# A change to a kernel

A Trainium2 kernel in raw Bass. Each change is traced through the code before it is run; then its result is given, and at the end why.

## The inputs

From the reference program:

~~~python
D_MODEL = 1024
BATCH = 1
SEQ = 256
DEPTH = 1
D_MIX = 1024
HG_HEADS = 4
HG_KDIM = 128
HG_VDIM = 128
HG_WIDTH = HG_HEADS * HG_VDIM
HG_CHUNK = 64
SW_HEADS = 4
SW_HDIM = 64
SW_WIDTH = SW_HEADS * SW_HDIM
SW_PATTERNS = ((128, 1), (512, 4), (2048, 16))
SW_BLOCK = 128
RK_HEADS = 4
RK_HDIM = 64
RK_WIDTH = RK_HEADS * RK_HDIM
RK_DECAY_LORA = 64
RK_AAA_LORA = 64
RK_MV_LORA = 32
RK_GATE_LORA = 128
RK_GN_EPS = 64e-5
HG_IN = 4 * HG_WIDTH
SW_IN = 3 * SW_WIDTH
RK_IN = 3 * RK_WIDTH + RK_DECAY_LORA + RK_AAA_LORA + RK_GATE_LORA
N_IN = HG_IN + SW_IN + RK_IN
D_FF = 2816
CONV_W = 3
PLE_DIM = 256
NORM_EPS = 1e-6
MEM_LEN = 256
EPS = 1e-6
NEG_INF = -1e30
CONV_WIDTH = 512
CONV_KERNEL = 31
NSA_HEADS = 8
HEAD_DIM = 64
NSA_WIDTH = NSA_HEADS * HEAD_DIM
NSA_KV_GROUPS = 2
HEADS_PER_GROUP = NSA_HEADS // NSA_KV_GROUPS
KV_WIDTH = NSA_KV_GROUPS * HEAD_DIM
MIX_WIDTH = CONV_WIDTH + NSA_WIDTH
ROT_DIM = HEAD_DIM // 4
ROPE_THETA = 500000.0
CMP_BLOCK = 32
CMP_STRIDE = 16
def setup_inputs(seed=0):
    out = dict(first_inputs(seed))
    for name, value in second_inputs(seed + 1).items():
        if name != "x":
            out[name + "_2"] = value
    return out
def setup_inputs(seed=0):
    import zlib
    import numpy as np
    out = dict(_drawn_inputs(seed))
    spreads = {}
    factors = {'norm_mix_g': 3.71,
     'norm_ffn_g': 4.109,
     'norm_ple_g': 8.0,
     'final_norm_g': 2.787,
     'hgrn_gnorm_g': 7.196,
     'rwkv_w2': 8.0,
     'rwkv_a0': 4.623,
     'rwkv_a2': 5.119,
     'rwkv_k_k': 6.656,
     'rwkv_k_a': 4.307,
     'rwkv_ln_w': 8.0,
     'rwkv_ln_b': 8.0,
     'ffn_conv_b': 4.439,
     'mix_norm_g_2': 5.917,
     'conv_dw_b_2': 3.35,
     'conv_ln_g_2': 6.249,
     'conv_ln_b_2': 7.512,
     'cmp_pos_2': 8.0,
     'cmp_b1_2': 8.0,
     'cmp_b2_2': 8.0,
     'mem_q_norm_g_2': 8.0,
     'mem_kv_norm_g_2': 8.0,
     'peer_norm_g_2': 8.0,
     'peer_w_q_2': 4.173,
     'peer_sub_keys_2': 4.145,
     'peer_u_2': 4.582,
     'peer_v_2': 4.157,
     'final_norm_g_2': 2.823}
    for name, (base, spread) in spreads.items():
        noise = np.random.default_rng([zlib.crc32(name.encode()), seed]).standard_normal(out[name].shape)
        drawn = base * np.exp(spread * noise) if base else spread * noise
        out[name] = jnp.asarray(drawn.astype(out[name].dtype))
    for name, factor in factors.items():
        out[name] = (out[name] * factor).astype(out[name].dtype)
    return out
~~~

## The kernel

This version passes the check below. Parts that the changes do not touch are left out, as marked.

~~~python
import concourse.bass as bass
import numpy as np
from concourse import mybir
from contextlib import ExitStack
F32 = mybir.dt.float32
F32R = mybir.dt.float32r
I32 = mybir.dt.int32
U32 = mybir.dt.uint32
ALU = mybir.AluOpType
ACT = mybir.ActivationFunctionType
AX = mybir.AxisListType
P = 128
T = 256
TT = T // P
D = 1024
KD = D // P
CW = 512
UNIT = 1024
UNITS = 4
EPS = 1e-6
NEG = -1e30
# ... lines 22 to 30 left out
NSA_H, NSA_G, NSA_D = 8, 2, 64
# ... lines 32 to 40 left out
EARLY = EARLY_SELECT + EARLY_GATES
# ... lines 42 to 45 left out
STREAM = {}
# ... lines 47 to 54 left out
    plan, at = {}, 0
# ... lines 56 to 64 left out
COLS, N_COLS = columns_plan()
# ... lines 66 to 70 left out
    first = []
# ... lines 72 to 85 left out
    rows = lambda a: a.reshape(TT, P, -1).transpose(1, 0, 2).reshape(P, -1)
# ... lines 87 to 90 left out
    second = [rows(np.where(k <= q, 0.0, NEG)), rows(seen * 1.0), rows(np.where(seen, 0.0, NEG))]
# ... lines 92 to 96 left out
class Lane:
    def __init__(self, sem, chained):
        self.sem, self.chained, self.n, self.steps, self.known = sem, chained, 0, [], {}
        self.strand, self.last = "main", {"main": 0}
    def now(self):
        return (self.sem, self.last[self.strand])
    def wait(self, *needs):
        for need in needs:
            if need is None or need[1] <= 0:
                continue
            sem, value = need
            if self.known.get(id(sem), 0) < value:
                self.known[id(sem)] = value
                self.steps.append(lambda e, sem=sem, value=value: e.wait_ge(sem, value))
    def do(self, f, *needs, own=None):
        self.wait(*needs)
        if self.chained if own is None else own:
            self.wait(self.now())
        self.n += 1
        self.last[self.strand] = self.n
        self.steps.append(lambda e: f(e).then_inc(self.sem, 1))
        return self.now()
    def quiet(self, f, *needs):
        self.wait(*needs)
        self.steps.append(f)
# ... lines 122 to 124 left out
class Banks:
    def __init__(self, pairs):
        self.pairs, self.free, self.strand = pairs, [()] * (2 * len(pairs)), "main"
        self.turn = {"main": 0}
        self.range = {"main": (4, 4)}
    def take(self, n=1):
        lo, count = self.range[self.strand]
        turn = self.turn[self.strand]
        if n == 2 and turn % 2:
            turn += 1
        at = lo + turn % count
        self.turn[self.strand] = turn + n
        needs = [x for b in range(at, at + n) for x in self.free[b]]
        return at, self.pairs[at // 2][:, at % 2 * 512:(at % 2 + n) * 512], needs
    def release(self, at, n, *tokens):
        for b in range(at, at + n):
            self.free[b] = tokens
def build(nc, stream, cols, rows, consts0, consts1, consts2, x, mem, positions, small_w, cmp_w1, cmp_w2, peer_keys, p_t, out):
    ctx = ExitStack()
    with ctx:
        def sb(name, shape, dt=F32):
            return ctx.enter_context(nc.sbuf_tensor(name, shape, dt))
        def sem(name):
            return ctx.enter_context(nc.semaphore(name))
        raw = [sb(f"raw{i}", [P, UNIT]) for i in range(UNITS)]
# ... lines 150 to 152 left out
        hid_hi, hid_lo = sb("hid_hi", [P, 2, T], F32R), sb("hid_lo", [P, 2, T], F32R)
        h = sb("h", [P, TT, D])
        xn = sb("xn", [P, TT, D])
        col = sb("col", [P, N_COLS])
# ... lines 157 to 163 stand in the diff
        misc = ps_misc[:, :, :].rearrange("p b n -> p (b n)")
        banks = Banks([ps_chunk[0][:, :], ps_chunk[1][:, :], misc[:, 0:1024], misc[:, 1024:2048]])
        s_w = [sem(f"s_w{i}") for i in range(UNITS)]
        s_hi1, s_hi = sem("s_hi1"), sem("s_hi")
        s_lo1, s_lo = sem("s_lo1"), sem("s_lo")
        s_use1, s_use = sem("s_use1"), sem("s_use")
        s_ev = sem("s_ev")
        s_out = sem("s_out")
        pe = Lane(sem("s_pe"), False)
        dve = Lane(sem("s_dve"), True)
        act = Lane(sem("s_act"), True)
        pool = Lane(sem("s_pool"), True)
        sp = Lane(sem("s_sp"), False)
        work = (pe, dve, act, pool)
        def c(name, i=0, n=1):
            return col[:, COLS[name][0] + i:COLS[name][0] + i + n]
# ... lines 180 to 203 left out
        def fence():
            totals = [lane.now() for lane in work] + [(s_use, UNITS * chunk_at[0]), (s_ev, chunk_at[0])]
            for lane in work + (sp,):
                lane.wait(*totals)
            banks.free = [()] * 8
        def mm(out, lhsT, rhs, start=True, stop=True):
            return lambda e: e.matmul(out, lhsT, rhs, start=start, stop=stop, skip_group_check=True)
# ... lines 211 to 254 left out
        through = []
# ... lines 256 to 260 left out
        def load(name, dst, src, *needs):
            if name not in sent:
                sent[name] = [sem("s_load_" + name), 0]
            group = sent[name]
# ... lines 265 to 271 stand in the diff
            def put(q, u):
                src = stream[u, :, :] if isinstance(u, int) else stream[bass.ds(u, 1), :, :].rearrange("a p n -> p (a n)")
                e.dma_start(raw[q][:, :], src).then_inc(s_w[q], 16)
            for q in range(UNITS):
                put(q, q)
            with e.Fori(1, chunk_at[0]) as i:
                for q in range(UNITS):
# ... lines 279 to 285 stand in the diff
                n, end = first, first + count
                while n < end and (n == first or n % 2):
                    body(e, n % 2, n, n // 2)
# ... lines 289 to 299 left out
        def split_hi(e, q, n):
            e.wait_ge(s_w[q], n * 16 + 16)
            for part, used_up, made in ((0, s_use1, s_hi1), (1, s_use, s_hi)):
                if not isinstance(n, int) or UNITS * n + q >= 2:
                    e.wait_ge(used_up, n * UNITS + (q - 1))
                s = slice(part * CW, part * CW + CW)
                e.activation(w_hi[q % 2][:, s], raw[q][:, s], ACT.Copy).then_inc(made, 1)
        def split_lo(e, q, n, parts=(0, 1)):
            for part, high, made in [((0, s_hi1, s_lo1), (1, s_hi, s_lo))[i] for i in parts]:
                e.wait_ge(high, n * UNITS + (q + 1))
                s = slice(part * CW, part * CW + CW)
                e.tensor_tensor(w_lo[q % 2][:, s], raw[q][:, s], w_hi[q % 2][:, s].bitcast(F32),
                                ALU.subtract).then_inc(made, 1)
        halves_of_unit = ((0, s_lo1, s_use1), (1, s_lo, s_use))
        split_ahead = [1]
        def split_chunks(first, count, act_hooks=(), dve_hooks=(), more=0, ahead=2):
            begin = split_ahead[0]
            split_ahead[0] = ahead
            for lane, split, hooks in ((act, split_hi, act_hooks), (dve, split_lo, dve_hooks)):
                def body(e, n, slot, hooked, begin=1, split=split, hooks=hooks):
                    def hook(part):
                        if hooked and part < len(hooks) and hooks[part]:
                            hooks[part](e, slot, n - 1)
# ... lines 323 to 329 left out
                def run(e, body=body, split=split, hooks=hooks):
# ... lines 331 to 343 left out
                        n += 1
                    if more:
                        with e.Fori(0, more - 1) as i:
# ... lines 347 to 353 stand in the diff
                lane.steps.append(run)
            chunk_at[0] = first + count
        def product3(e, o, stationary, moving, start, stop):
            for i, (a, b) in enumerate(((0, 0), (1, 0), (0, 1))):
# ... lines 358 to 360 left out
        def room(e, n):
            if not isinstance(n, int) or n > 1:
                e.wait_ge(s_ev, n - 1)
        def multiply(name, token_major, by_k=()):
            first, count = STREAM[name]
            def made_x(e, n, k):
                if isinstance(n, int) and n == first and by_k and k % 2 == 0:
                    for sem, value in by_k[k // 2]:
                        e.wait_ge(sem, value)
            def body(e, slot, n, half):
                room(e, n)
                for q in range(UNITS):
                    w = (w_hi[q % 2], w_lo[q % 2])
                    for part, made, used_up in halves_of_unit:
                        e.wait_ge(made, n * UNITS + (q + 1))
# ... lines 376 to 394 left out
        def dense(first, count, token_major, evac, *needs):
            s_bank = (s_eva, s_ev)
            def split(u):
                act.quiet(lambda e: split_hi(e, u % UNITS, u // UNITS))
                pool.quiet(lambda e: split_lo(e, u % UNITS, u // UNITS, (0,)))
                dve.quiet(lambda e: split_lo(e, u % UNITS, u // UNITS, (1,)))
# ... lines 401 to 446 left out
        split_up_to, dense_end = [0], UNITS * STREAM["w_out"][0] + 1
        def evacuated(n, *lanes):
            while out_of_dense[0] < n:
                yield "early"
            for lane in lanes:
                lane.wait((s_ev, n), (s_eva, n))
        def copy_hook(first, dst):
            def hook(e, slot, m):
                e.wait_ge(s_use, m * UNITS + UNITS)
                at = m - first
                e.activation(dst(at) if isinstance(at, int) else dst(bass.ds(at, 1)), ps_chunk[slot][:, :],
                             ACT.Copy).then_inc(s_ev, 1)
# ... lines 459 to 480 stand in the diff
                done = pe.do(lambda e, i=i, s=s: e.transpose(ps[0:rows_out, i * P:(i + 1) * P], s, ident),
                             *needs, *free)
            tokens = evac(ps[0:rows_out, 0:len(srcs) * P], done)
            banks.release(at, banks_n, *tokens)
            return tokens
        def into_x(src, k, gain, needs):
            for i in range(src.shape[1] // T):
                piece = src[:, i * T:(i + 1) * T]
                act.do(lambda e, i=i, piece=piece: e.activation(x_hi[:, k + i, :], piece, ACT.Copy, scale=gain(k + i)),
                       *needs, own=False)
            for i in range(src.shape[1] // T):
                piece = src[:, i * T:(i + 1) * T]
                v = dve.do(lambda e, i=i, piece=piece: e.scalar_tensor_tensor(
                    out=x_lo[:, k + i, :], in0=piece, scalar=gain(k + i), in1=x_hi[:, k + i, :].bitcast(F32),
                    op0=ALU.mult, op1=ALU.subtract), act.now(), own=False)
            return (v,)
        def feature_major(src, gain, needs, k0=0, tiles=KD):
            by_k = []
            for b in range(tiles // 2):
                pieces = [src[:, t, k * P:(k + 1) * P] for k in (2 * b, 2 * b + 1) for t in range(TT)]
                by_k.append(turn(pieces, needs, lambda ps, done, b=b: into_x(ps, k0 + 2 * b, gain, [done])))
            return by_k
# ... lines 503 to 508 left out
        def softmax(products, heads, length, scale, add, mult, gate, weights, needs, stats):
# ... lines 510 to 523 left out
            if mult is None and length >= P:
                v = dve.do(lambda e: e.tensor_scalar(top, top, -1.0, None, ALU.mult))
                yield
                for hd in range(heads):
                    a = act.do(lambda e, hd=hd: e.activation(weights[:, hd, :], weights[:, hd, :], ACT.Exp,
                                                             bias=top[:, hd:hd + 1], accum_out=den[:, hd:hd + 1]),
                               v, own=False)
# ... lines 531 to 541 left out
                dve.do(lambda e: e.tensor_reduce(den, weights, AX.X, ALU.add))
            dve.do(lambda e: e.reciprocal(den, den))
            if gate is not None:
                dve.do(lambda e: e.tensor_tensor(den, den, gate, ALU.mult))
# ... lines 546 to 558 stand in the diff
        strict, inclusive, head_ones = masks[:, 7, :], masks[:, 8, :], masks[:, 9, :]
        restart = k1[:, 10 * P:10 * P + D]
        sw_held = k1[:, 10 * P + D:10 * P + D + 512].rearrange("p (t n) -> p t n", t=TT)
        sw_add = k1[:, 10 * P + D + 512:10 * P + D + 1024].rearrange("p (t n) -> p t n", t=TT)
        head_pick = k1[:, 10 * P + D + 1024:10 * P + D + 1026]
        mixed = xn
        lora = cut(2 * T)
# ... lines 566 to 579 stand in the diff
        zq, zf = Z[:, 2, :], Z[:, 3, :]
        zb = Z[:, 4, :].rearrange("p (k t) -> p k t", t=T)
        zi, zg = (Z[:, n, :].rearrange("p (t n) -> p t n", t=TT) for n in (5, 6))
# ... lines 583 to 732 left out
        def rwkv():
# ... lines 734 to 737 left out
            U, RH = picks[:, 2, :], cut(T)
# ... lines 739 to 969 left out
        def memory_tokens():
# ... lines 971 to 983 left out
            for b in range(KD // 2):
                pieces = [h[:, t, k * P:(k + 1) * P] for k in (2 * b, 2 * b + 1) for t in range(TT)]
                tokens = turn(pieces, [v, a], lambda ps, done, b=b: into_x(
# ... lines 987 to 989 left out
        kv = nc.dram_tensor("memory_kv", [4, P, UNIT], F32, kind="Internal").ap()
        s_kv = [sem(f"s_kv{slot}") for slot in range(2)]
        tokens_turned, first_chunks_read = [], []
        def dense_chunks():
# ... lines 994 to 998 left out
            for first, token_major in ((k_first, False), (v_first, True)):
                for n in (first, first + 1):
                    act.wait(*first_chunks_read, *[(s_kv[n % 2], 16)] * (n > k_first + 1))
                    yield from dense(n, 1, token_major, lambda n: Z[:, n % 2, :], *tokens_turned)
                    act.quiet(lambda e, n=n: e.dma_start(kv[n - k_first], Z[:, n % 2, :]).then_inc(s_kv[n % 2], 16),
# ... lines 1004 to 1007 left out
        weave(MIXERS_ORDER, dense=(0, 2, dense_chunks()), rwkv=(4, 4, rwkv()), hgrn=(2, 2, hgrn_and_windows()),
              memory=(0, 2, memory_tokens()))
        act.wait((s_kv[0], 32), (s_kv[1], 32))
        dve.wait((s_lo1, dense_end))
        fence()
        x_again = load("x_again", h[:, :, :], x.rearrange("(t p) n -> p t n", p=P))
        plain = lambda k: c("one")
# ... lines 1015 to 1029 stand in the diff
            def newest_tap(e, slot, m):
                i = m - first
                e.wait_ge(s_use, m * UNITS + UNITS)
                if not isinstance(i, int) or i > 1:
# ... lines 1034 to 1040 left out
            def older_taps(e, slot, m):
                i = m - first
                for lag in (1, 2):
                    for piece in range(4):
# ... lines 1045 to 1047 left out
                        if lag == 2:
                            e.wait_ge(s_sum, i * 8 + (piece + 1))
                        o = UC[:, slot, piece, lag:T]
                        e.scalar_tensor_tensor(out=o, in0=ps_chunk[slot][:, piece * T:(piece + 1) * T - lag],
                                               scalar=col[:, bass.ds(at + (2 - lag), 1)], in1=o, op0=ALU.mult,
                                               op1=ALU.add).then_inc(s_sum, 1)
                e.wait_ge(s_sum, i * 8 + 8)
                e.sem_inc(s_ev, 1)
# ... lines 1056 to 1060 left out
            s_silu, s_gl = sem("s_silu"), sem("s_gl")
            def gated(e, slot, m):
                i = m - first
                e.wait_ge(s_silu, i + 1)
                if not isinstance(i, int) or i > 1:
                    e.wait_ge(s_gl, i - 1)
                gv = GV[:, slot, :].rearrange("p (a t) -> p a t", a=2)
                e.tensor_tensor(gv, UC[:, slot, 0:2, :], UC[:, slot, 2:4, :], ALU.mult).then_inc(s_gv, 1)
                e.wait_ge(s_gv, i + 1)
                e.tensor_copy(GT_hi[:, bass.ds(i * 2, 2), :], gv).then_inc(s_gt, 1)
            def low_parts(e):
                def one(i, slot):
                    e.wait_ge(s_gt, i + 1)
                    e.tensor_tensor(GT_lo[:, bass.ds(i * 2, 2), :], GV[:, slot, :].rearrange("p (a t) -> p a t", a=2),
                                    GT_hi[:, bass.ds(i * 2, 2), :].bitcast(F32), ALU.subtract).then_inc(s_gl, 1)
# ... lines 1076 to 1085 left out
            for k in range(2):
                piece = PL[:, k * T:(k + 1) * T]
                a = act.do(lambda e, k=k, piece=piece: e.activation(hid_hi[:, k, :], piece, ACT.Copy))
                into_p = dve.do(lambda e, k=k, piece=piece: e.tensor_tensor(
# ... lines 1090 to 1096 stand in the diff
            def rows_of(e, u, x, k, out, begin, end):
                for half, made, used_up in halves_of_unit:
                    e.wait_ge(made, UNITS * first + u + 1)
                    for t in range(TT):
                        last = product3(e, out(t, half), [a[:, k, t * P:(t + 1) * P] for a in x],
                                        [w[u % 2][:, half * CW:(half + 1) * CW] for w in (w_hi, w_lo)], begin, end)
                    last.then_inc(used_up, 1)
            def proj(e):
                for k in range(2):
                    rows_of(e, k, (hid_hi, hid_lo), k, lambda t, half: ps_misc[:, 2 * t + half, :], k == 0, k == 1)
            def down(e):
                for k in range(NF):
                    if k % 2 == 0:
                        e.wait_ge(s_gl, k // 2 + 1)
                    rows_of(e, 2 + k, (GT_hi, GT_lo), k,
                            lambda t, half: ps_chunk[t][:, half * CW:(half + 1) * CW], k == 0, k == NF - 1)
            pe.steps.append(proj)
            pe.wait((s_ev, first))
            pe.steps.append(down)
            act.wait((s_use, UNITS * first + 2))
# ... lines 1117 to 1163 stand in the diff
            load("second", k2, consts2)
            load("second", pos_raw.bitcast(I32), positions)
            causal = k2[:, 0:512].rearrange("p (t n) -> p t n", t=TT)
# ... lines 1167 to 1175 stand in the diff
            for lane in (act, pe, dve):
                lane.wait(have)
            got = [(s_ev, first + 5)] * 5
# ... lines 1179 to 1186 left out
        def conv_module(Z2, got):
            pad = CONV_K - 1
            U = cut(CONV_T, T + pad)
            Y = cut(CONV_T, T)
            half = 16
            diagonals = [cut(half, P), Z2[:, 0:2, :].rearrange("p a (j n) -> p (a j) n", n=P)]
            tiles = lambda n: Z2[:, n, :].rearrange("p (k t) -> p k t", t=T)
            a = act.do(lambda e: e.activation(Z2[:, 1, :], Z2[:, 1, :], ACT.Sigmoid), got[1])
            dve.do(lambda e: e.memset(U[:, :, 0:pad], 0.0))
            made = dve.do(lambda e: e.tensor_tensor(U[:, :, pad:pad + T], tiles(0), tiles(1), ALU.mult), a, got[0])
# ... lines 1197 to 1200 left out
            for k in range(CONV_T):
# ... lines 1202 to 1214 left out
                a = act.do(lambda e, k=k, ps=ps: e.activation(Y[:, k, :], ps[:, 0:T], ACT.Identity,
                                                              bias=c("conv_dw_b_2", k)), used_up[1])
# ... lines 1217 to 1247 left out
        def nsa(Z2, got, causal, seen, seen_add, inv, pos_raw, cmpw1, cmpw2, attend):
# ... lines 1249 to 1256 left out
            GA = cut(TT, 24)
# ... lines 1258 to 1369 left out
            def tile(t, v=v):
# ... lines 1371 to 1404 left out
                for hd in range(NSA_H):
# ... lines 1406 to 1412 left out
                    for i, (a, b) in enumerate(terms):
                        done = pe.do(mm(o, a, b, i == 0, i == len(terms) - 1), act.now(), *free)
                yield
# ... lines 1416 to 1432 stand in the diff
            def tile(t):
                W, PT, stats = buffers[t]
                def products(ps, needs):
# ... lines 1436 to 1446 left out
                for hd in range(MEM_H):
                    for k in range(TT):
                        done = pe.do(mm(ps[:, hd * T:(hd + 1) * T], PT[:, k, hd * P:(hd + 1) * P],
                                        VM[:, k, hd * T:(hd + 1) * T], k == 0, k == 1), act.now(), *free)
                yield
                v = dve.do(lambda e, ps=ps: e.tensor_copy(OM[:, t, :], ps), done)
# ... lines 1453 to 1460 stand in the diff
            V16 = cut(32, 16)
            I16 = cut(32, 16)
            IU = cut(32, 16)
            C, CR = cut(16, T), cut(16, T)
            B16, PU = cut(16, 16), cut(16, 16)
            EQ = cut(2048)
            AB = cut(2, T)
# ... lines 1468 to 1476 stand in the diff
            pe.wait(have_keys)
            scored = [None] * 32
            for t in range(TT):
# ... lines 1480 to 1490 left out
            def top16(src, rest, count, values, indices, ready=None):
# ... lines 1492 to 1499 left out
                for n, step in enumerate(passes):
                    before = dve.now()
                    for i in range(count):
                        dve.do(lambda e, step=step, i=i: step(e, i), before, ready[i] if ready and n == 0 else None,
                               own=False)
# ... lines 1505 to 1508 left out
            half = lambda a, t, s: a[:, 16 * t:16 * t + 16, :].rearrange("p (h s) k -> p h s k", s=2)[:, :, s, :]
# ... lines 1510 to 1541 left out
        early = nc.dram_tensor("early_rows", [EARLY, P, T], F32, kind="Internal").ap()
        s_spill = [sem(f"s_spill{b}") for b in range(2)]
        s_gel, s_own, s_hih, s_hid = (sem(n) for n in ("s_gel", "s_own", "s_hih", "s_hid"))
# ... lines 1545 to 1674 left out
        def peer_experts():
# ... lines 1676 to 1722 left out
            def vector_early(e):
                def four(c):
                    for q in range(UNITS):
                        if not isinstance(c, int) or c * 4 + q >= 2:
                            e.wait_ge(s_use, c * 4 + (v0 + q - 1))
# ... lines 1728 to 1733 left out
            def unused(e, u):
                e.wait_ge(s_lo, u + 1)
                e.wait_ge(s_use, u)
                e.sem_inc(s_use1, 1)
                e.sem_inc(s_use, 1)
            def tensor_rest(e):
# ... lines 1740 to 1749 left out
                with e.Fori(1, rest // 2) as m:
                    for b in range(2):
                        u_row(b, m * 2 + b)
# ... lines 1753 to 1760 stand in the diff
                e.activation(gel[b], ps_chunk[b][:, 0:T], ACT.Gelu_apprx_tanh).then_inc(s_gel, 1)
# ... lines 1762 to 1768 stand in the diff
                            split(e, 2 * b + 1, m + first)
                            split(e, (2 * b + 2) % 4, m + (first + b))
                            work_on_row(e, b, m * 2 + b)
                    split(e, 0, first)
# ... lines 1773 to 1805 stand in the diff
            @block.sync
            def _(e):
                sp.emit(e)
# ... lines 1809 to 1827 left out
def lay_out(a):
# ... lines 1829 to 1831 left out
    parts = {}
# ... lines 1833 to 1847 left out
    for name, (first, count) in STREAM.items():
# ... lines 1849 to 1855 left out
    rest = peer[2 * EARLY:]
    rest[0:2 * (P - EARLY):2] = u[EARLY:]
    rest[3:2 * (P - EARLY) + 3:2] = v[EARLY:]
    cols = np.zeros((P, N_COLS), np.float32)
    def put(name, value):
        at, n = COLS[name]
        cols[:, at:at + n] = value
    tiles = lambda v: v.reshape(-1, P).T
    for name, (at, n) in COLS.items():
# ... lines 1865 to 1875 left out
    rows = np.zeros((4, D), np.float32)
    for name, (at, n) in ROWS_1.items():
        rows[0, at:at + n] = a[name].reshape(-1)
    rows[1] = a["final_norm_g"]
    rows[2, 0:64] = a["cmp_b2_2"][0, 1]
    rows[3] = a["final_norm_g_2"]
# ... lines 1882 to 1902 left out
~~~

## The check

Each version is built for the chip and then run in the instruction-level simulator with its race detector on. The run must end, and the outputs must be finite and agree with the reference within bounds. A version can fail by a data race, a semaphore race, a deadlock, NaN or inf, wrong values, a read of memory that it has not written, or a refusal by the build. The simulator fills memory that was never written with NaN and refuses most reads of bytes that still belong to an earlier tile.

## Change 1, to the kernel above

~~~diff
--- before.py
+++ after.py
@@ -157,7 +157,7 @@
         row = sb("row", [P, D])
         ident_iota = sb("ident_iota", [P, 2 * P])
         picks = sb("picks", [P, 3, T])
-        ss = sb("ss", [P, 8])
+        ss = sb("ss", [P, 20])
         ident, iota = ident_iota[:, 0:P], ident_iota[:, P:2 * P]
         ps_chunk = [ctx.enter_context(nc.psum_tensor(f"ps_chunk{i}", [P, 1024], F32)) for i in range(2)]
         ps_misc = ctx.enter_context(nc.psum_tensor("ps_misc", [P, 4, 512], F32))
@@ -265,7 +265,7 @@
             group[1] += 16
             act.quiet(lambda e: e.dma_start(dst, src).then_inc(group[0], 16), *needs)
             return tuple(group)
-        have_x = load("x", h[:, :, :], x.rearrange("(t p) n -> p t n", p=P))
+        have_x = [load(f"x{t}", h[:, t, :], x[t * P:(t + 1) * P, :]) for t in range(TT)]
         load("first", ident_iota[:, :], consts0)
         have_first = load("first", col[:, :], cols)
         def feed(e):
@@ -279,7 +279,7 @@
                     e.wait_ge(s_lo1, i * UNITS + (q + 1 - UNITS))
                     e.wait_ge(s_lo, i * UNITS + (q + 1 - UNITS))
                     put(q, i * UNITS + q)
-        sp.wait(have_x)
+        sp.wait(*have_x)
         sp.steps.append(feed)
         def over_chunks(lane, first, count, body):
             def run(e):
@@ -347,7 +347,8 @@
                             body(e, i + n, 0, False)
                     else:
                         for hook in hooks:
-                            hook(e, (n - 1) % 2, n - 1)
+                            if hook:
+                                hook(e, (n - 1) % 2, n - 1)
                         for q in range(1, ahead):
                             split(e, q, n)
                 lane.wait((s_ev, first))
@@ -459,22 +460,36 @@
             return hook
         def chunk_rows(Z):
             return lambda at: Z[:, at, :] if isinstance(at, int) else Z[:, at, :].rearrange("p a n -> p (a n)")
-        def rms(src, *needs, tiles=(None, None)):
+        PART, BIAS, ROOT, INV = 0, 4, 6, 8
+        diagonal = picks[:, 0, :].rearrange("p (t n) -> p t n", t=TT)
+        s_part, s_sum = sem("s_part"), sem("s_sum_h")
+        parts_made, sums_made = [0], [0]
+        def square(t, cols, at, *needs):
+            return act.do(lambda e: e.activation(xn[:, t, cols], h[:, t, cols], ACT.Square, accum_out=ss[:, at:at + 1]),
+                          *needs, own=False)
+        def prepare_root():
+            act.quiet(lambda e: e.activation(ss[:, 15:16], c("one"), ACT.Sqrt))
+        def inverse_root(squared, bias, *needs, scale=1.0 / D):
+            made = []
             for t in range(TT):
-                act.do(lambda e, t=t: e.activation(xn[:, t, :], src[:, t, :], ACT.Square, accum_out=ss[:, t:t + 1]),
-                       *needs, tiles[t], own=False)
-            root = act.do(lambda e: e.activation(ss[:, 2:4], ss[:, 0:2], ACT.Sqrt, scale=1.0 / D, bias=c("eps")))
-            return dve.do(lambda e: e.reciprocal(ss[:, 4:6], ss[:, 2:4]), root)
-        def rms_scale(src, *needs, tiles=(None, None)):
-            inverse = rms(src, *needs, tiles=tiles)
-            v = dve.do(lambda e: e.tensor_scalar(xn[:, 0, :], src[:, 0, :], ss[:, 4:5], None, ALU.mult), tiles[0])
-            a = act.do(lambda e: e.activation(xn[:, 1, :], src[:, 1, :], ACT.Copy, scale=ss[:, 5:6]), inverse)
-            return [v, a]
-        def rms_gain(src, dst, gain_ready, *needs):
-            rms(src, *needs)
-            return [dve.do(lambda e, t=t: e.scalar_tensor_tensor(
-                out=dst[:, t, :], in0=src[:, t, :], scalar=ss[:, 4 + t:5 + t], in1=row[:, :], op0=ALU.mult,
-                op1=ALU.mult), gain_ready) for t in range(TT)]
+                root = act.do(lambda e, t=t: e.activation(ss[:, ROOT + t:ROOT + t + 1], ss[:, 2 + t:3 + t], ACT.Sqrt,
+                                                          scale=scale, bias=bias(t)), squared[t], *needs, own=False)
+                dve.do(lambda e, t=t: e.reciprocal(ss[:, INV + t:INV + t + 1], ss[:, ROOT + t:ROOT + t + 1]), root)
+                made.append(dve.do(lambda e, t=t: e.tensor_scalar(diagonal[:, t, :], ident, ss[:, INV + t:INV + t + 1],
+                                                                  None, ALU.mult)))
+            return made
+        half_bias = lambda t: ss[:, BIAS + t:BIAS + t + 1]
+        def scaled_x(src, gain, diagonals, between=None):
+            by_k = []
+            for b in range(KD // 2):
+                at, ps, free = banks.take()
+                for i, (k, t) in enumerate(((k, t) for k in (2 * b, 2 * b + 1) for t in range(TT))):
+                    done = pe.do(mm(ps[:, i * P:(i + 1) * P], src[:, t, k * P:(k + 1) * P], diagonal[:, t, :]),
+                                 diagonals[t], *free)
+                tokens = into_x(ps, 2 * b, gain, [done])
+                banks.release(at, 1, *tokens)
+                by_k.append(tokens)
+            return by_k
         def turn(srcs, needs, evac, rows_out=P, banks_n=1):
             at, ps, free = banks.take(banks_n)
             for i, s in enumerate(srcs):
@@ -546,13 +561,35 @@
             return dve.do(lambda e: e.tensor_tensor(weights, weights, wide(den), ALU.mult))
         def add_projection(name, by_k=()):
             first, count = multiply(name, True, by_k)
-            def hook(e, slot, m):
+            parts, sums = parts_made[0], sums_made[0]
+            parts_made[0], sums_made[0] = parts + TT, sums + TT
+            def add(e, slot, m):
+                if m == first:
+                    e.wait_ge(s_use, m * UNITS + UNITS)
+                    e.tensor_tensor(h[:, :, 0:CW], h[:, :, 0:CW],
+                                    ps_chunk[slot][:, :].rearrange("p (t n) -> p t n", t=TT), ALU.add).then_inc(s_ev, 1)
+                    return
+                e.wait_ge(s_part, parts + TT)
+                e.tensor_scalar(ss[:, BIAS:BIAS + TT], ss[:, PART:PART + TT], 1.0 / D, EPS, ALU.mult, ALU.add)
                 e.wait_ge(s_use, m * UNITS + UNITS)
-                at = (m - first) * CW
-                e.tensor_tensor(h[:, :, at:at + CW], h[:, :, at:at + CW],
-                                ps_chunk[slot][:, :].rearrange("p (t n) -> p t n", t=TT), ALU.add).then_inc(s_ev, 1)
-            split_chunks(first, count, dve_hooks=(hook,))
-            return (s_ev, first + count)
+                for t in range(TT):
+                    e.tensor_tensor(h[:, t, CW:D], h[:, t, CW:D], ps_chunk[slot][:, t * CW:(t + 1) * CW],
+                                    ALU.add).then_inc(s_sum, 1)
+                e.wait_ge(s_sum, sums + TT)
+                e.sem_inc(s_ev, 1)
+            def first_squares(e, slot, m):
+                if m == first:
+                    e.wait_ge(s_ev, first + 1)
+                    for t in range(TT):
+                        e.activation(xn[:, t, 0:CW], h[:, t, 0:CW], ACT.Square,
+                                     accum_out=ss[:, PART + t:PART + t + 1]).then_inc(s_part, 1)
+                    e.activation(ss[:, 15:16], c("one"), ACT.Sqrt)
+            split_chunks(first, count, act_hooks=(None, first_squares), dve_hooks=(add,))
+            return [(s_sum, sums + t + 1) for t in range(TT)]
+        def normed_x(gain, added, *bias_made):
+            dve.wait(*added)
+            squared = [square(t, slice(CW, D), 2 + t, added[t]) for t in range(TT)]
+            return scaled_x(h, gain, inverse_root(squared, half_bias, *bias_made))
         Z = cut(8, 1024)
         k1 = cut(consts1.shape[1])
         masks = k1[:, 0:10 * P].rearrange("p (m n) -> p m n", m=10)
@@ -566,14 +603,18 @@
         dve.wait(have_first)
         act.wait(have_first)
         pe.wait(have_first)
-        act.wait(have_x)
-        dve.wait(have_x)
-        scaled = rms_scale(h)
+        prepare_root()
+        squared = [square(t, slice(0, D), 2 + t, have_x[t]) for t in range(TT)]
+        diagonals = inverse_root(squared, lambda t: c("eps"))
+        pe.wait(*have_x)
         have_rows = load("rows", row[:, :], rows[0:1, :].broadcast_to([P, D]))
         load("k1", k1, consts1)
         have_lora = load("k1", lora, small_w)
-        turned = feature_major(xn, lambda k: c("norm_mix_g", k), scaled)
-        have_tokens = load("memory", h[:, :, :], mem.rearrange("(t p) n -> p t n", p=P), *scaled)
+        for lane, parts in ((act, None), (pool, (0,)), (dve, (1,))):
+            lane.quiet((lambda e: split_hi(e, 0, 0)) if parts is None else (lambda e, parts=parts: split_lo(e, 0, 0, parts)))
+        split_up_to[0] = 1
+        turned = scaled_x(h, lambda k: c("norm_mix_g", k), diagonals)
+        have_tokens = load("memory", h[:, :, :], mem.rearrange("(t p) n -> p t n", p=P), pe.now())
         turned_last = turned[-1]
         pe.wait(*turned[-1])
         zc = Z[:, 0:2, :].rearrange("p c (k t) -> p (c k) t", t=T)
@@ -1015,15 +1056,13 @@
         sp_out = [0]
         t = feature_major(mixed, plain, [dve.now()])
         dve.wait(x_again)
-        summed = add_projection("w_out", t)
-        fence()
-        def ffn():
+        added = add_projection("w_out", t)
+        def ffn(added):
             phase("ffn", ("GT_hi", [P, NF, T], F32R), ("GT_lo", [P, NF, T], F32R), ("arena", [P, 8192], F32))
             GT_hi, GT_lo = places["GT_hi"], places["GT_lo"]
             UC = cut(2, 4, T)
             GV = cut(2, 512)
-            scaled = rms_scale(h)
-            t = feature_major(xn, lambda k: c("norm_ffn_g", k), scaled)
+            t = normed_x(lambda k: c("norm_ffn_g", k), added)
             first, count = multiply("ffn_up", False, t)
             tap0 = COLS["ffn_conv"][0]
             s_tap, s_sum, s_gv, s_gt = (sem(n) for n in ("s_tap", "s_sum", "s_gv", "s_gt"))
@@ -1090,7 +1129,7 @@
                     hid_lo[:, k, :], piece, hid_hi[:, k, :].bitcast(F32), ALU.subtract), a)
             down_first, down_count = STREAM["ple_proj, ffn_down"]
             split_chunks(first, count, act_hooks=(newest_tap, gate_silu), dve_hooks=(older_taps, gated), more=down_count)
-            ffn_down(GT_hi, GT_lo, s_gl, down_first, down_count, into_p)
+            return ffn_down(GT_hi, GT_lo, s_gl, down_first, down_count, into_p)
         def ffn_down(GT_hi, GT_lo, s_gl, first, count, into_p):
             pe.wait(into_p, *[x for b in range(4, 8) for x in banks.free[b]])
             places["ple"] = cut(2 * D)
@@ -1117,47 +1156,105 @@
             proj_out = act.do(lambda e: e.activation(places["ple"], ps_misc[:, :, :].rearrange("p b n -> p (b n)"), ACT.Copy))
             for b in range(4, 8):
                 banks.free[b] = (proj_out,)
+            prepare_root()
+            def half_sum(t, half):
+                cols = slice(half * CW, (half + 1) * CW)
+                return dve.do(lambda e: e.tensor_tensor(h[:, t, cols], h[:, t, cols], ps_chunk[t][:, cols], ALU.add),
+                              own=False)
+            dve.wait((s_use1, UNITS * (first + count)))
+            half_sums = [half_sum(t, 0) for t in range(TT)]
+            squared = [square(t, slice(0, CW), PART + t, half_sums[t]) for t in range(TT)]
             dve.wait((s_use, UNITS * (first + count)))
-            for t in range(TT):
-                v = dve.do(lambda e, t=t: e.tensor_tensor(h[:, t, :], h[:, t, :], ps_chunk[t][:, :], ALU.add))
-            dve.quiet(lambda e: e.sem_inc(s_ev, count), v)
+            half_sums = [half_sum(t, 1) for t in range(TT)]
+            dve.quiet(lambda e: e.sem_inc(s_ev, count), half_sums[-1])
+            bias_made = dve.do(lambda e: e.tensor_scalar(ss[:, BIAS:BIAS + TT], ss[:, PART:PART + TT], 1.0 / D, EPS,
+                                                         ALU.mult, ALU.add), *squared)
             for lane, split in ((act, split_hi), (dve, split_lo)):
                 lane.quiet(lambda e, split=split: split(e, 1, first + count))
             chunk_at[0] = first + count
-            fence()
-        ffn()
-        def ple_and_norm():
+            return *half_sums, bias_made
+        added = ffn(added)
+        def ple_and_norm(added):
             ple = places["ple"].rearrange("p (t n) -> p t n", t=TT)
             gate = cut(TT, D)
             have_gain = load("gain", row[:, :], rows[1:2, :].broadcast_to([P, D]))
-            scaled = rms_scale(h)
-            t = feature_major(xn, lambda k: c("norm_ple_g", k), scaled)
+            t = normed_x(lambda k: c("norm_ple_g", k), added[:TT], *added[TT:])
             first, count = multiply("ple_gate", True, t)
+            halves = [slice(0, CW), slice(CW, D)]
             def hook(e, slot, m):
                 e.wait_ge(s_use, m * UNITS + UNITS)
-                at = (m - first) * CW
-                e.activation(gate[:, :, at:at + CW], ps_chunk[slot][:, :].rearrange("p (t n) -> p t n", t=TT),
-                             ACT.Sigmoid).then_inc(s_ev, 1)
+                at = m - first
+                if at == 0:
+                    e.activation(gate[:, :, halves[0]], ps_chunk[slot][:, :].rearrange("p (t n) -> p t n", t=TT),
+                                 ACT.Sigmoid).then_inc(s_ev, 1)
+                    return
+                for t in range(TT):
+                    e.activation(gate[:, t, halves[1]], ps_chunk[slot][:, t * CW:(t + 1) * CW],
+                                 ACT.Sigmoid).then_inc(s_gate, 1)
+                e.wait_ge(s_gate, TT)
+                e.sem_inc(s_ev, 1)
+                e.activation(ss[:, 15:16], c("one"), ACT.Sqrt)
             def gated_sum(e, slot, m):
-                e.wait_ge(s_ev, m + 1)
-                cols = slice((m - first) * CW, (m - first + 1) * CW)
-                e.tensor_tensor(gate[:, :, cols], gate[:, :, cols], ple[:, :, cols], ALU.mult).then_inc(s_ple, 1)
-                e.wait_ge(s_ple, m - first + 1)
+                at = m - first
+                cols = halves[at]
+                if at == 0:
+                    e.wait_ge(s_ev, first + 1)
+                else:
+                    e.wait_ge(s_square, 2 * TT)
+                    e.tensor_scalar(ss[:, 12:14], ss[:, PART:PART + TT], EPS / D, EPS * EPS, ALU.mult,
+                                    ALU.add).then_inc(s_bias, 1)
+                    e.wait_ge(s_bias, 1)
+                    e.scalar_tensor_tensor(out=ss[:, 12:14], in0=ss[:, 10:12], scalar=1.0 / D, in1=ss[:, 12:14],
+                                           op0=ALU.mult, op1=ALU.add).then_inc(s_bias, 1)
                 for t in range(TT):
+                    if at:
+                        e.wait_ge(s_gate, t + 1)
+                    e.tensor_tensor(gate[:, t, cols], gate[:, t, cols], ple[:, t, cols], ALU.mult).then_inc(s_ple, 1)
+                for t in range(TT):
+                    e.wait_ge(s_ple, at * TT + t + 1)
                     e.tensor_tensor(h[:, t, cols], h[:, t, cols], gate[:, t, cols], ALU.add).then_inc(s_ple_sum[t], 1)
-            s_ple, s_ple_sum = sem("s_ple"), [sem(f"s_ple_sum{t}") for t in range(TT)]
-            split_chunks(first, count, act_hooks=(hook,), dve_hooks=(gated_sum,))
-            summed = [(s, count) for s in s_ple_sum]
-            for lane in (act, dve):
-                lane.wait(*summed)
-            tokens = rms_gain(h, h, have_gain)
-            return tokens
-        normed = ple_and_norm()
+                for t in range(TT):
+                    e.wait_ge(s_ple_sum[t], at + 1)
+                    e.tensor_tensor(xn[:, t, cols], h[:, t, cols], row[:, cols], ALU.mult).then_inc(s_gain[t], 1)
+            def first_squares(e, slot, m):
+                if m == first:
+                    cols = halves[0]
+                    for src, made, at, over in ((h, s_ple_sum, PART, gate), (xn, s_gain, 10, ple)):
+                        for t in range(TT):
+                            e.wait_ge(made[t], 1)
+                            e.activation(over[:, t, cols], src[:, t, cols], ACT.Square,
+                                         accum_out=ss[:, at + t:at + t + 1]).then_inc(s_square, 1)
+            s_ple, s_gate, s_square, s_bias = (sem(n) for n in ("s_ple", "s_gate", "s_square", "s_bias"))
+            s_ple_sum, s_gain = ([sem(f"s_{n}{t}") for t in range(TT)] for n in ("ple_sum", "gain"))
+            dve.wait(have_gain)
+            split_chunks(first, count, act_hooks=(hook, first_squares), dve_hooks=(gated_sum,))
+            squared = []
+            for src, made, at, over in ((h, s_ple_sum, 16, gate), (xn, s_gain, 2, ple)):
+                for t in range(TT):
+                    squared.append(act.do(lambda e, src=src, t=t, at=at, over=over: e.activation(
+                        over[:, t, halves[1]], src[:, t, halves[1]], ACT.Square, accum_out=ss[:, at + t:at + t + 1]),
+                        (made[t], 2), own=False))
+            dve.wait((s_bias, 2), *[(x[t], 2) for x in (s_ple_sum, s_gain) for t in range(TT)])
+            dve.do(lambda e: e.scalar_tensor_tensor(out=ss[:, BIAS:BIAS + TT], in0=ss[:, 16:18], scalar=EPS / D,
+                                                    in1=ss[:, 12:14], op0=ALU.mult, op1=ALU.add), squared[1])
+            bias_ready = dve.now()
+            act.wait(bias_ready)
+            return squared[2:]
+        def own_norm():
+            at = ss[:, 16:18]
+            sums = dve.do(lambda e: e.tensor_tensor(at, at, ss[:, PART:PART + TT], ALU.add))
+            root = act.do(lambda e: e.activation(at, at, ACT.Sqrt, scale=1.0 / D, bias=c("eps")), sums)
+            inverse = dve.do(lambda e: e.reciprocal(at, at), root)
+            dve.do(lambda e: e.tensor_scalar(h[:, 0, :], xn[:, 0, :], ss[:, 16:17], None, ALU.mult))
+            act.do(lambda e: e.activation(h[:, 1, :], xn[:, 1, :], ACT.Copy, scale=ss[:, 17:18]), inverse)
+        squared = ple_and_norm(added)
         def mixers_2():
+            t = scaled_x(xn, lambda k: c("mix_norm_g_2", k), inverse_root(squared, half_bias))
+            own_norm()
             phase("mixers_2", ("arena", [P, 31232], F32))
             Z2 = cut(5, 1024)
             cmpw1, cmpw2 = cut(2, 16, P), cut(2 * NSA_D)
-            load("second", cmpw1.rearrange("p a b c -> p (a b c)"), cmp_w1)
+            load("second", cmpw1.rearrange("p a b c -> p (a b c)"), cmp_w1, dve.now(), act.now())
             load("second", cmpw2, cmp_w2)
             k2 = cut(consts2.shape[1])
             pos_raw = cut(TT)
@@ -1167,9 +1264,7 @@
             seen = k2[:, 512:544].rearrange("p (t n) -> p t n", t=TT)
             seen_add = k2[:, 544:576].rearrange("p (t n) -> p t n", t=TT)
             inv = k2[:, 576:584]
-            scaled = rms_scale(h, tiles=normed)
-            have = load("second", row[:, :], rows[2:3, :].broadcast_to([P, D]), *normed)
-            t = feature_major(xn, lambda k: c("mix_norm_g_2", k), scaled)
+            have = load("second", row[:, :], rows[2:3, :].broadcast_to([P, D]))
             first, _ = multiply("w_in_2 feature", False, t)
             multiply("w_in_2 token", True)
             split_chunks(first, 5, act_hooks=(copy_hook(first, chunk_rows(Z2)),))
@@ -1416,17 +1511,16 @@
                 v = dve.do(lambda e, ps=ps, t=t: e.tensor_copy(NS[:, t, :], ps), done)
                 banks.release(at, 1, v)
             attend += [tile, NS]
-        def memory():
+        def memory(added, *ends):
             used[0] = 0
             QM, KM, VM = cut(8, T), cut(8, T), cut(TT, D)
             buffers = [(cut(MEM_H, T), cut(TT, MEM_H * P), cut(8)) for _ in range(TT)]
             OM = cut(TT, D)
             four = lambda dst: lambda at: dst[:, 4 * at:4 * at + 4, :].rearrange("p k t -> p (k t)")
             for n in range(2):
-                load("kv", KM[:, 4 * n:4 * n + 4, :].rearrange("p k t -> p (k t)"), kv[n])
+                load("kv", KM[:, 4 * n:4 * n + 4, :].rearrange("p k t -> p (k t)"), kv[n], *ends)
                 have_kv = load("kv", VM[:, :, n * CW:(n + 1) * CW], kv[2 + n].rearrange("p (t n) -> p t n", t=TT))
-            scaled = rms_scale(h)
-            t = feature_major(xn, lambda k: c("mem_q_norm_g_2", k), scaled)
+            t = normed_x(lambda k: c("mem_q_norm_g_2", k), added)
             q_first, _ = multiply("mem_q", False, t)
             split_chunks(q_first, 2, act_hooks=(copy_hook(q_first, four(QM)),))
             ready = (s_ev, q_first + 2)
@@ -1453,8 +1547,9 @@
                 banks.release(at, 2, v)
             interleave(memory0=(0, 4, tile(0), 1), memory1=(4, 4, tile(1), 1))
             t = feature_major(OM, plain, [dve.now()])
-            add_projection("mem_o", t)
-        def peer_select():
+            ends = [lane.now() for lane in work]
+            return add_projection("mem_o", t), *ends
+        def peer_select(added, *ends):
             used[0] = 0
             QP = cut(16, T)
             SC, SR = cut(32, P), cut(32, P)
@@ -1468,9 +1563,10 @@
             PK = cut(3, T)
             st = cut(32)
             keys = cut(2048)
+            for lane in work:
+                lane.wait(*ends)
             have_keys = load("keys", keys, peer_keys)
-            scaled = rms_scale(h)
-            t = feature_major(xn, lambda k: c("peer_norm_g_2", k), scaled)
+            t = normed_x(lambda k: c("peer_norm_g_2", k), added)
             first, count = multiply("peer_q", False, t)
             split_chunks(first, count, act_hooks=(copy_hook(first, chunk_rows(
                 QP.rearrange("p (c k) t -> p c (k t)", k=4))),), ahead=1)
@@ -1753,8 +1849,6 @@
                         v_row(1 - b, m * 2 + (b - 1))
                 unused(e, u0 + 2 * rest)
                 v_row(1, rest - 1, end=True)
-                unused(e, u0 + 2 * rest + 2)
-                unused(e, u0 + 2 * rest + 3)
             def gelu(e, b, j):
                 e.wait_ge(s_use, j * 2 + (u0 + 1))
                 e.wait_ge(s_own, j + (EARLY - 1))
@@ -1762,7 +1856,7 @@
             def gated(e, b, j):
                 e.wait_ge(s_gel, j + (EARLY + 1))
                 gate_row(e, b, b, j + EARLY)
-            def rows(split, work_on_row):
+            def row_pairs(split, work_on_row):
                 def run(e):
                     def pair(m):
                         for b in range(2):
@@ -1773,33 +1867,54 @@
                     pair(0)
                     with e.Fori(1, rest // 2) as m:
                         pair(m)
-                    for q in range(1, UNITS):
-                        split(e, q, first + rest // 2)
+                    split(e, 1, first + rest // 2)
                 return run
+            have_gain = load("gain_2", xn[:, 0, :], rows[3:4, :].broadcast_to([P, D]))
             dve.wait((s_lo1, v0), (s_lo, v0))
             pe.steps += [tensor_early, tensor_rest]
-            act.steps += [activation_early, rows(split_hi, gelu)]
-            dve.steps += [vector_early, rows(split_lo, gated)]
-            dve.wait((s_use, u0 + UNITS * count))
-            hf = h[:, :, :].rearrange("p t n -> p (t n)")
-            summed = dve.do(lambda e: e.tensor_tensor(hf, hf, ps_misc[:, :, :].rearrange("p b n -> p (b n)"), ALU.add))
-            act.wait(summed)
-        def finish():
-            have_gain = load("gain_2", row[:, :], rows[3:4, :].broadcast_to([P, D]))
-            for t, v in enumerate(rms_gain(h, xn, have_gain)):
+            act.steps += [activation_early, row_pairs(split_hi, gelu)]
+            dve.steps += [vector_early, row_pairs(split_lo, gated)]
+            prepare_root()
+            gain, hg = xn[:, 0, :], [raw[2 + t][:, :] for t in range(TT)]
+            halves = [slice(0, CW), slice(CW, D)]
+            dve.wait(have_gain, *[(s_w[2 + t], 16 * (first + count)) for t in range(TT)])
+            act.wait((s_own, P))
+            squared = []
+            for half, done in ((0, s_use1), (1, s_use)):
+                dve.wait((done, u0 + 2 * rest + 2))
+                added = [dve.do(lambda e, t=t, half=half: e.tensor_tensor(
+                    h[:, t, halves[half]], h[:, t, halves[half]], ps_misc[:, 2 * t + half, :], ALU.add), own=False)
+                    for t in range(TT)]
+                squared.append([act.do(lambda e, t=t, half=half: e.activation(
+                    row[:, halves[t]], h[:, t, halves[half]],
+                    ACT.Square, accum_out=ss[:, 2 * half + t:2 * half + t + 1]), added[t], own=False) for t in range(TT)])
+                for t in range(TT):
+                    scaled = dve.do(lambda e, t=t, half=half: e.tensor_tensor(hg[t][:, halves[half]], h[:, t, halves[half]],
+                                                                   gain[:, halves[half]], ALU.mult), added[t], own=False)
+                if half == 0:
+                    dve.do(lambda e: e.tensor_scalar(ss[:, BIAS:BIAS + TT], ss[:, 0:TT], 1.0 / D, EPS, ALU.mult, ALU.add),
+                           *squared[0])
+            act.wait(dve.now())
+            roots = [act.do(lambda e, t=t: e.activation(ss[:, ROOT + t:ROOT + t + 1], ss[:, 2 + t:3 + t], ACT.Sqrt,
+                                                        scale=1.0 / D, bias=half_bias(t)), squared[1][t], own=False)
+                     for t in range(TT)]
+            inverse = dve.do(lambda e: e.reciprocal(ss[:, INV:INV + TT], ss[:, ROOT:ROOT + TT]), *roots)
+            scaled = [dve.do(lambda e: e.tensor_scalar(hg[0], hg[0], ss[:, INV:INV + 1], None, ALU.mult)),
+                      act.do(lambda e: e.activation(hg[1], hg[1], ACT.Copy, scale=ss[:, INV + 1:INV + 2]),
+                             inverse)]
+            for t in range(TT):
                 sp_out[0] += 16
-                act.quiet(lambda e, t=t: e.dma_start(out[t * P:(t + 1) * P, :], xn[:, t, :]).then_inc(s_out, 16), v)
+                act.quiet(lambda e, t=t: e.dma_start(out[t * P:(t + 1) * P, :], hg[t]).then_inc(s_out, 16), scaled[t])
         mixers_2()
-        pe.wait(act.now(), dve.now())
-        add_projection("w_out_2")
-        fence()
-        memory()
-        fence()
-        peer_select()
+        ends = [lane.now() for lane in work]
+        for lane in work:
+            lane.wait(*ends)
+        added = add_projection("w_out_2")
+        added = memory(added, *ends)
+        peer_select(*added)
         fence()
         peer_gates()
         peer_experts()
-        finish()
         act.wait((s_out, sp_out[0]))
         memory_of.close()
         with nc.Block() as block:
~~~

### Trace

1. Hunks in order.
- `ss` grows from 8 to 20 columns.
- `have_x` becomes two loads, `s_load_x0` and `s_load_x1`. `sp.wait(*have_x)` follows.
- The tail of `split_chunks` skips None hooks.
- `rms`, `rms_scale` and `rms_gain` go. `square`, `inverse_root` and `scaled_x` come: the PE multiplies `src` by `diagonal` (in `picks[:, 0, :]`) into banks 4 to 7.
- `add_projection` gains `s_part`, `s_sum` and split halves.
- At the start, unit 0 is split early and `split_up_to[0] = 1`.
- `ffn`, `ffn_down` and `ple_and_norm` lose their fences and pass tokens.
- `own_norm` is new. `memory` and `peer_select` take `ends`.
- `peer_experts` ends two units earlier, and the final norm uses `raw[2]`, `raw[3]`, `row` and `xn[:, 0, :]`.

2. Start. Each square waits on `have_x[t]`, and `pe.wait(*have_x)` covers the PE reads of h. `ident` is covered by `have_first` on act, dve and pe. The memory DMA over h waits on `pe.now()`. Those matmuls waited on the diagonals, the diagonals on the roots, and the roots on `squared[t]`, so the act reads of h are also behind it. Unit 0: `split_hi(e, 0, 0)` waits on `s_w[0]` 16, fed by sp after both x loads. Those loads sit earlier on the act queue, so there is no cycle. Pool takes part 0 and dve part 1, the same division as `split(u)` in `dense`.

3. `scaled_x` shape and legality. lhsT is `src[:, t, k*P:(k+1)*P]` (tokens by features) and rhs is a 128x128 fp32 diagonal, so the output is features by tokens, scaled by the inverse root. Four products of 128 columns fill one 512-column bank. Each has start=True on disjoint columns and nothing accumulates later, so clearing written bits is harmless under the Trainium skill's PSUM page. `into_x` has dve wait on act, so the two never read one bank together.

4. Does rewriting the diagonal race with earlier PE reads? dve's last `into_x` op waited on act, which waited on `done` from the PE. dve then writes the next diagonal in its own order. Closed by `[done]` in `into_x`. Whether another lane uses `picks[:, 0, :]` sits in left-out lines; only `U = picks[:, 2, :]` shows.

5. `add_projection` with count 2. On act, hook part 1 in chunk first+1 waits `s_ev` >= first+1. dve supplies that in part 0 of the same chunk, after `s_use` reaches 4*first+4. PE work on chunk `first` needs only splits issued before either hook, so no circle forms. The last dve hook waits `s_part` >= parts+2; act has made both in first_squares. Then two adds raise `s_sum` to sums+2, and `s_ev` gets its second count. The tokens are `sums+1` and `sums+2`.

6. `e.tensor_scalar(ss[:, BIAS...])` has no increment of its own. Is act's root ordered after it? Act waits on `s_sum`, raised by later dve instructions. The Trainium skill's VectorE page says the next held op starts only once the pipe empties, and one intervening DVE op removes the stale read; that queue is strict FIFO. Two adds intervene, and `e.wait_ge(s_sum, sums + TT)` follows. Some risk is left here, though small. The dummy writes to `ss[:, 15:16]` have no reader.

7. The fence after w_out is gone. The arena is re-planned for ffn, but the fence before `x_again` still stands, and afterwards only buffers outside the arena, such as h, xn, x_hi, x_lo, `ss` and the weights, are touched. Act's square over `xn[:, t, 0:CW]` comes after `s_ev` first+1, hence after the transposes of `mixed`. Inside `ffn`, a local `s_sum` shadows the outer one, but `add` and `normed_x` close over the outer scope or use tokens.

8. `ffn_down`. `s_use1` >= 4*(first+count) means half 0 of the last unit is in, since `rows_of` increments it after both t. dve reads columns 0:512 of `ps_chunk[t]` while the PE writes 512:1024, which is another bank. Values: 2+22 units make 24, six chunks, in agreement. `bias_made` waits on `*squared`. `places["ple"]` is written by `proj_out`; the PE waits on it through `banks.free[4..7]`, and dve later waits on larger act counts.

9. `ple_and_norm`. Chunk one: sigmoid on half 0, `s_ev` first+1, then dve mult (`s_ple` 1, 2), add (`s_ple_sum[t]` 1), gain (`s_gain[t]` 1). Act squares overwrite `gate` half 0 after `s_ple_sum` and `ple` half 0 after `s_gain`, both past their readers. `s_square` reaches 4 = 2*TT, which dve awaits. Last: `s_gate` 1, 2, `s_ple` 3, 4, and waits at 2+t+1. Do the algebra and reference agree? The double norm is x*g / sqrt(mean(x²g²) + eps*(mean(x²)+eps)). `ss[12:14]` = PART*EPS/D + EPS² + ss[10:12]/D, `BIAS` adds ss16*EPS/D, and the root adds ss2/D. That is exact.

10. `own_norm`. It sums ss16 with PART after BIAS read ss16 (dve chained). h is rewritten after `squared[1]` was waited by dve, and act waited on `s_gain`. The new arena's first DMA waits on `dve.now(), act.now()`; the `row` load follows on the act queue, after its dve readers.

11. `memory` and `peer_select`. All work lanes wait on `ends` before `add_projection("w_out_2")`, so the kv loads into `used[0] = 0` space are ordered by `*ends`. After memory, `ends` is taken behind the `OM` transposes, and each lane waits on it in `peer_select`. `return add_projection(...), *ends` matches `peer_select(*added)`.

12. The tail of the experts. Splits now end at unit q=1 of chunk first+rest//2. The PE's last unit is u0+2*rest+1, giving counts u0+2*rest+2, the value dve awaits on both semaphores. The old total u0+UNITS*count was two above, so count = rest//2+1 and the final `s_w` value 16*(first+count) is right. `feed` fills `raw[2]` and `raw[3]` only after `s_lo` of the prior chunk, so writing hg after `s_w` is ordered on both sides.

13. Is `row` scratch written twice unordered? Half 1's squares wait on dve adds, which follow the BIAS op waiting on `*squared[0]`, so they are ordered. `act.wait((s_own, P))` fits gelu's `j + (EARLY - 1)` counting. half-0 banks `2*t` are read while the PE is in banks `2*t+1`; `v_row`'s body is left out. The name `rows` is freed by `row_pairs`, so `rows[3:4]` is the DRAM tensor. Whether the experts use xn is left out too, but a fence precedes them.

14. Weighing. No printed line gives a fault. The riskiest new accesses are the unincremented BIAS write, closed by act's wait on `s_sum`, which the later dve adds raise, and the reuse of `raw[2+t]`, closed by the `s_w` wait. Left-out users of `picks` and xn keep a margin of doubt. The forecast is that the version should pass; a data race would be the first alternative.

Verdict before the run: it passes the check (chance of passing: 77 in 100).

### Result

The version passed the check. It also gave the right result on a Trainium2 chip.

## Why change 1 passed

A near version failed with a data race:

~~~text
RaceCondition: Single-core race (core 0)
READ(ss) without proper synchronization with prior op WRITE(ss) which is DVE instruction #516, but this READ is only synchronized with DVE instructions through #515.
Prior Instruction I-7200 : DVE TensorScalarPtr wait:S[s_act]>=110 out=[dt.float32@ss_set+4:[[20, 128], [1, 2]]] in=[dt.float32@ss_set:[[20, 128], [1, 2]], 0.0009765625, 0.000001] op0=AluOpType.mult reverse0=False op1=AluOpType.add reverse1=False apply_transpose=False is_tensor_scalar_addr=False is_scalar_tensor_tensor=False is_tensor_tensor_scan=False negate_second_output=False  update:S[s_dve]++1
[cut]
~~~

From that version to this one (the hunks that bear on the fault; 3 others are left out):

~~~diff
--- before.py
+++ after.py
@@ -470,9 +470,9 @@
         def prepare_root():
             act.quiet(lambda e: e.activation(ss[:, 15:16], c("one"), ACT.Sqrt))
-        def inverse_root(squared, bias, scale=1.0 / D):
+        def inverse_root(squared, bias, *needs, scale=1.0 / D):
             made = []
             for t in range(TT):
                 root = act.do(lambda e, t=t: e.activation(ss[:, ROOT + t:ROOT + t + 1], ss[:, 2 + t:3 + t], ACT.Sqrt,
-                                                          scale=scale, bias=bias(t)), squared[t], own=False)
+                                                          scale=scale, bias=bias(t)), squared[t], *needs, own=False)
                 dve.do(lambda e, t=t: e.reciprocal(ss[:, INV + t:INV + t + 1], ss[:, ROOT + t:ROOT + t + 1]), root)
                 made.append(dve.do(lambda e, t=t: e.tensor_scalar(diagonal[:, t, :], ident, ss[:, INV + t:INV + t + 1],
@@ -587,8 +587,8 @@
             split_chunks(first, count, act_hooks=(None, first_squares), dve_hooks=(add,))
             return [(s_sum, sums + t + 1) for t in range(TT)]
-        def normed_x(gain, added):
+        def normed_x(gain, added, *bias_made):
             dve.wait(*added)
             squared = [square(t, slice(CW, D), 2 + t, added[t]) for t in range(TT)]
-            return scaled_x(h, gain, inverse_root(squared, half_bias))
+            return scaled_x(h, gain, inverse_root(squared, half_bias, *bias_made))
         Z = cut(8, 1024)
         k1 = cut(consts1.shape[1])
@@ -1168,10 +1168,10 @@
             half_sums = [half_sum(t, 1) for t in range(TT)]
             dve.quiet(lambda e: e.sem_inc(s_ev, count), half_sums[-1])
-            dve.do(lambda e: e.tensor_scalar(ss[:, BIAS:BIAS + TT], ss[:, PART:PART + TT], 1.0 / D, EPS, ALU.mult, ALU.add),
-                   *squared)
+            bias_made = dve.do(lambda e: e.tensor_scalar(ss[:, BIAS:BIAS + TT], ss[:, PART:PART + TT], 1.0 / D, EPS,
+                                                         ALU.mult, ALU.add), *squared)
             for lane, split in ((act, split_hi), (dve, split_lo)):
                 lane.quiet(lambda e, split=split: split(e, 1, first + count))
             chunk_at[0] = first + count
-            return half_sums
+            return *half_sums, bias_made
         added = ffn(added)
         def ple_and_norm(added):
@@ -1179,5 +1179,5 @@
             gate = cut(TT, D)
             have_gain = load("gain", row[:, :], rows[1:2, :].broadcast_to([P, D]))
-            t = normed_x(lambda k: c("norm_ple_g", k), added)
+            t = normed_x(lambda k: c("norm_ple_g", k), added[:TT], *added[TT:])
             first, count = multiply("ple_gate", True, t)
             halves = [slice(0, CW), slice(CW, D)]
~~~

The easiest place to break is the `BIAS` pair in `ss` columns 4 and 5, made at the end of `ffn_down` and read by act as `half_bias(t)` in `inverse_root`. Before that root, act waits only on `added[t]`, that is `half_sums`. The `tensor_scalar` that writes `BIAS` comes one counted dve step later, so those waits do not cover it. The line that does is `squared[t], *needs, own=False`. It is fed by `return *half_sums, bias_made` and `normed_x(..., added[:TT], *added[TT:])`.

The near version returned only `half_sums`, and its root waited on `squared[t]` alone. Its message names DVE #516, writing two columns at `ss_set+4` from `ss_set` with 0.0009765625 and 0.000001. That is this `BIAS` op. A read was synchronized only through #515, which fits `half_sums[-1]`. The reader is not printed; it is likely the first Sqrt root.

The rule is from the message: a cross-engine read must be synchronized with the producing engine's instructions through the producing one (here #516) or a later one, and not only through an earlier one. The Trainium skill's overview page agrees that engines synchronize only through semaphores.

Other `BIAS` writes have their own cover: `s_sum` raised by later dve adds, `act.wait(bias_ready)`, and `act.wait(dve.now())`. Three other hunks also differ between the two versions and are not printed; the note on the diff says that they do not bear on the fault.

The trace in hindsight. The forecast was right. The decisive place was only half traced: step 8 says "`bias_made` waits on `*squared`", which orders the write after its inputs, but never asks what makes act's root wait for the write. That is `*needs` in `inverse_root`. Step 6 asked this question only for `add_projection`, where two counted adds follow the write, and step 14 named that one among the two riskiest accesses, without this one. Recounted and sound: 24 units in six chunks, `s_square` 4, the double-norm algebra, and `count` = rest//2 + 1. Step 13 rested on left-out lines for `v_row` and `xn`, and on a guess for `s_own`. Step 4 left other users of `picks[:, 0, :]` open. The pass settles these doubts for the simulator, and the chip run gave the right result.

To carry over. When a change removes fences and passes tokens instead, check for every small statistic written on one engine and read on another that the reader's wait reaches the writer's own count, not just the count of an earlier instruction on that engine.
